# A change to a kernel

A Trainium2 kernel in raw Bass. Each change is traced through the code before it is run; then its result is given, and at the end why.

## The inputs

From the reference program:

~~~python
D_MODEL = 1024
BATCH = 1
SEQ = 1024
DEPTH = 2
DEC_BATCH = 8
DEC_SEQ = 8
PAST_LEN = 4096
PAGE_SIZE = 128
N_META = 16
W_A = D_MODEL // 4
W_B = D_MODEL // 4
W_C = D_MODEL // 2
D_MIX = W_A + W_B + W_C
H_A = 4
BW_A = W_A // H_A
CONV_W = 4
LRU_C = 8.0
HD_B = 64
H_B = W_B // HD_B
LORA_W = 32
LORA_A = 32
GN_EPS = 64e-5
H_C = 8
V_DIM = W_C // H_C
NOPE_DIM = 64
ROPE_DIM = 32
Q_RANK = D_MODEL // 4
KV_RANK = D_MODEL // 4
ROPE_THETA = 10000.0
Q_BLOCK = 128
ATTN_SCALE = (NOPE_DIM + ROPE_DIM) ** -0.5
DN_ALPHA = (2 * DEPTH) ** 0.25
DN_BETA = (8 * DEPTH) ** -0.25
_SEG = (W_A, W_A, W_B, W_B, Q_RANK, KV_RANK, ROPE_DIM, W_C)
D_IN = sum(_SEG)
SPLIT_IDX = tuple(int(i) for i in np.cumsum(_SEG)[:-1])
F32 = jnp.float32
NEG_INF = -1e30
kernel_name = 'hymba_rglru_rwkv7_mla_step'
~~~

The reference program's inputs, by name, type and shape:

~~~text
x_prompt: float32 [1, 1024, 1024]
x_sample: float32 [8, 8, 1024]
cache_ckv: float32 [2, 320, 128, 256]
cache_krope: float32 [2, 320, 128, 32]
state_conv: float32 [2, 8, 3, 256]
state_lru: float32 [2, 8, 256]
state_shift: float32 [2, 8, 256]
state_wkv: float32 [2, 8, 4, 64, 64]
page_table: int32 [8, 32]
meta_tokens: float32 [16, 1024]
w_in: float32 [2, 1024, 2080]
conv_w: float32 [2, 4, 256]
conv_b: float32 [2, 256]
lru_wr: float32 [2, 4, 64, 64]
lru_br: float32 [2, 256]
lru_wi: float32 [2, 4, 64, 64]
lru_bi: float32 [2, 256]
lru_lambda: float32 [2, 256]
rk_mix: float32 [2, 5, 256]
rk_wr: float32 [2, 256, 256]
rk_wk: float32 [2, 256, 256]
rk_wv: float32 [2, 256, 256]
rk_w0: float32 [2, 256]
rk_w1: float32 [2, 256, 32]
rk_w2: float32 [2, 32, 256]
rk_a0: float32 [2, 256]
rk_a1: float32 [2, 256, 32]
rk_a2: float32 [2, 32, 256]
rk_kk: float32 [2, 256]
rk_ka: float32 [2, 256]
rk_rk: float32 [2, 4, 64]
rk_gn_g: float32 [2, 256]
rk_gn_b: float32 [2, 256]
q_norm: float32 [2, 256]
kv_norm: float32 [2, 256]
w_uq: float32 [2, 256, 768]
w_uk: float32 [2, 256, 8, 64]
w_uv: float32 [2, 256, 8, 64]
w_out: float32 [2, 1024, 1024]
ln_g: float32 [2, 1024]
ln_b: float32 [2, 1024]
~~~

## The kernel

This version passes the check below. Parts that the changes do not touch are left out, as marked.

~~~python
from contextlib import ExitStack
import numpy as np
import concourse.bass as bass
from concourse import mybir
F32 = mybir.dt.float32
I32 = mybir.dt.int32
U32 = mybir.dt.uint32
ALU = mybir.AluOpType
ACT = mybir.ActivationFunctionType
AX = mybir.AxisListType.X
P = 128
DEPTH = 2
# ... lines 13 to 16 left out
NB, TS = 8, 8
# ... lines 18 to 20 left out
G = T // NG
GP = TP - 2 * G
WA = 256
CW = 4
LRU_C = 8.0
H_B, HD = 4, 64
# ... lines 27 to 29 left out
R = 256
# ... lines 31 to 42 left out
CH = 32
# ... lines 44 to 48 left out
for _n, _w in (("conv_w", 2 * CW), ("conv_b", 2), ("br", 2), ("bi", 2), ("lam", 2), ("mix", 10),
# ... lines 50 to 53 left out
C_ID, C_MX, C_ME, C_MS, C_MI, C_B32, C_ONE, C_GT, C_CAUS = range(9)
C_SQ = 9 * P
C_ROPE = C_SQ
C_ROW = C_ROPE + T
C_NEW = C_ROW + RT
C_EPS = C_NEW + 2 * TS
# ... lines 60 to 62 left out
def constants():
# ... lines 64 to 75 left out
    for n, m in enumerate(sq):
# ... lines 77 to 146 left out
        def sem(name, per_layer=True):
            if name not in named:
                named[name] = ctx.enter_context(nc.semaphore(name))
                if per_layer:
                    m.layer_sems.append(named[name].num)
            return named[name]
        m.sem = sem
        m.psum = ctx.enter_context(nc.psum_tensor("psum", [P, 8, 512], F32))
        m.bank = [m.psum[:, i, :] for i in range(8)]
# ... lines 156 to 187 left out
def project_block(nc, m):
    sem, layer, const = m.sem, m.layer, m.const
# ... lines 190 to 229 left out
    with nc.Block() as block:
# ... lines 231 to 341 left out
        def _(act):
# ... lines 343 to 345 left out
            nc.scalar.activation(lam[:, 1, :], lam[:, 0, :], ACT.Exp, scale=-1.0).then_inc(s_lam, 1)
            act.wait_ge(s_c8, 1)
            nc.scalar.activation(lam[:, 3, :], lam[:, 2, :], ACT.Ln).then_inc(s_lam, 1)
            for job, i in Z_JOBS:
                name = Z_TILES[i]
                if job == "z":
# ... lines 352 to 354 left out
                    for n in range(NG):
                        src = bank[n][:, 0:G]
                        w = G if n < 2 else GP
                        if name[0] == "g":
                            if (n, i) == (0, Z_TILES.index("g6")):
                                act.wait_ge(s_m2, 2)
                            last = nc.scalar.activation(mixed[:, b, span(n)], src, ACT.Silu)
                        elif name == "kr":
                            last = nc.scalar.copy(kr[64:P, span(n)], bank[n][64:P, 0:G])
                        elif name[:-1] in sq:
                            if (name, n) == ("ckv1", 0):
                                act.wait_ge(s_kr, 1)
                            nc.scalar.copy({"cq": cq, "ckv": ckv}[name[:-1]][:, b, span(n)], src)
                            last = nc.scalar.activation(sq[name[:-1]][:, b, span(n)], src, ACT.Square)
                        else:
# ... lines 370 to 373 left out
                            last = nc.scalar.copy(to[:, b, off + n * G:off + n * G + w], src[:, 0:w])
                            if n == 2:
                                last = nc.scalar.copy(smpl, src[:, GP:G].rearrange("p (s t) -> p s t", s=NB))
# ... lines 377 to 383 left out
                if job == "tanh":
                    act.wait_ge(s_c8, 6)
                    act.wait_ge(s_auxe, 12)
                    for b in range(2):
                        nc.scalar.activation(th[:, b, :], r_sb[:, b, :], ACT.Tanh,
                                             scale=c8[:, 1, b:b + 1]).then_inc(s_tanh, 1)
                if job == "exp":
                    act.wait_ge(s_tanh, 2)
                    for b in range(2):
                        nc.scalar.activation(r_sb[:, b, :], r_sb[:, b, :], ACT.Exp,
                                             scale=c8[:, 0, b:b + 1]).then_inc(s_exp, 1)
# ... lines 395 to 398 left out
                if job == "norm":
                    for n in range(NG):
# ... lines 401 to 404 left out
                        nc.scalar.activation(root[:, k % 2, :], aux[(AUX_AT[job, i] + n) % 2][:, 0:G], ACT.Sqrt,
                                             scale=1.0 / R, bias=const[:, C_EPS:C_EPS + 1]).then_inc(s_auxe, 1)
        @block.vector
        def _(dve):
# ... lines 409 to 429 left out
            for b in range(2):
                dve.wait_ge(s_ze, b + 1)
                for tap in range(CW):
                    w = par(m, "conv_w", 2 * tap + b)
                    for out, src in ((xc[:, b, 0:TP], ua[:, b, tap:tap + TP]),
                                     (smp(xc[:, b, :]), ua_s[b][:, :, tap:tap + TS])):
                        if tap == 0:
                            ins = nc.vector.tensor_scalar(out, src, w, par(m, "conv_b", b), ALU.mult, ALU.add)
                        else:
                            ins = nc.vector.scalar_tensor_tensor(out, src, w, out, ALU.mult, ALU.add)
# ... lines 440 to 466 left out
            for i, name in enumerate(("ckv", "cq")):
# ... lines 468 to 489 left out
BESIDE = {
    "prod": [("low", 1, 0), ("read", -1, 0), ("proj", 1, 0), ("norm", -2, 0)],
    "n2": [("proj", 1, 1), ("lora", 1, 0), ("write", -1, 0)],
    "z1": [("read", -1, 1), ("proj", 1, 2), ("decay", 1, 0), ("centre", -2, 0)],
    "z2": [("write", -1, 1), ("sums", 1, 0), ("finish", -2, 0)],
    "z3": [("read", -1, 2), ("keys_norm", 1, 0)],
    "mid": [("write", -1, 2), ("gate", -2, 0)],
    "zf": [("read", -1, 3), ("unit", 1, 0), ("keys_decay", 1, 0)],
    "wu": [("write", -1, 3), ("out", -1, 0), ("flip", 1, 0)],
    "wt": [("bonus", 1, 0), ("mix", 2, 0)]}
FRONT = [("mix", 0), ("low", 0), ("proj", 0), ("proj", 1), ("proj", 2), ("lora", 0), ("decay", 0), ("sums", 0),
         ("keys_norm", 0), ("unit", 0), ("keys_decay", 0), ("flip", 0), ("bonus", 0)]
RWKV_ORDER = [(f, 0, k) for f, k in FRONT] + [("mix", 1, 0)]
for _t in range(RT + 2):
    for _s in SOLVE:
        RWKV_ORDER += [(_n, _t + _d, _k) for _n, _d, _k in [(_s, 0, 0)] + BESIDE[_s] if 0 <= _t + _d < RT]
def rwkv_weights(m):
    w = Memory()
    w.rkw, w.w1, w.w2 = carve(m.work[:, X_AT + DK * T:], (2, 3, WA), (2, 2 * LORA), (2, WA))
    w.prow, w.s_in = carve(m.work[:, W_AT[1] + 8 * Z_COLS - 8 * Z_AT[Z_LOADS[-2]]:W_AT[0]], (7, WA), (NB, 2, HD))
    return w
def rwkv_block(nc, m):
    sem, layer, const = m.sem, m.layer, m.const
    s_ld = m.s_ld
    m.s_wq, m.s_wk, m.s_wuv = sem("s_wq"), sem("s_wk"), sem("s_wuv")
    s_fold = sem("s_fold")
    s_gnt = sem("s_gnt")
    s_mix = sem("s_mix")
    s_lo1 = sem("s_lo1")
    s_lo1e = sem("s_lo1e")
    s_rkv = sem("s_rkv")
    s_rkve = sem("s_rkve")
    s_lo2 = sem("s_lo2")
    s_lo2e = sem("s_lo2e")
    s_sg = sem("s_sg")
    s_kk = sem("s_kk")
    s_cum = sem("s_cum")
    s_p = sem("s_p2")
    s_sq = sem("s_sq2")
    s_ss = sem("s_ss")
    s_rn = sem("s_rn")
    s_keys = sem("s_keys")
    s_hat = sem("s_hat")
    s_fl = sem("s_fl")
    s_fle = sem("s_fle")
    s_bon = sem("s_bon")
    s_bv = sem("s_bv")
    s_pe = {k: sem("s_pe_" + k) for k in SOLVE}
    s_x = sem("s_x")
    s_pow = {k: sem("s_pow_" + k) for k in ("n2", "n4", "n8")}
    s_turn = {k: sem("s_turn_" + k) for k in ("n2", "n4", "z3")}
    s_akv = sem("s_akv")
    s_z = sem("s_z2")
    s_mid = sem("s_mid")
    s_wu = sem("s_wu")
    s_wte = sem("s_wte")
    s_rd = sem("s_rd")
    s_u = sem("s_u")
    s_wr = sem("s_wr")
    s_state = sem("s_state")
    s_o2 = sem("s_o2")
    s_ob = sem("s_ob")
    s_var = sem("s_var2")
    s_gr = sem("s_gr")
    s_nb = sem("s_nb")
    s_xh = sem("s_xh")
    s_on = sem("s_on")
    s_of = sem("s_of")
# ... lines 558 to 563 stand in the diff
     bbkm, rk, sc4, na, btkt, rt, bk, bv, pc, net, nd, z, n2, n2t, n4, n4t, n8, zt, mid, wu, wt, u, ob, stats,
     mv, nb, xh, on) = carve(
        m.work[:, 0:X_AT + DK * T], (2, 2, 2 * LORA), (1 + NB, 2, HD), (2, 2, HD),
        (2,), (10,), (2, P), (3, 2, P), (2, P), (WA,), (WA,), (3, WA), (2 * WA,), (WA,), (WA,), (4, WA), (WA,), (WA,),
        (2, H_B), (2, WA), (WA,), (H_B,), (2, 2, WA), (2, WA), (WA,), (3, 2, WA), (3, WA),
        (3, 2, P // CH), (H_B, CH), (H_B, CH), (5, H_B, CH), *([(H_B, CH)] * 7), (2, 2, 2 * P), (2, 2 * P),
        (2, P), (WA,), (H_B, 6), (H_B, 4), (H_B,), (WA,), (WA,))
    fm, X = carve(m.work[:, X_AT + DK * T + 2262:], (2, 2, 4 * P), (2, H_B, P))
    ident = const[:, 0:P]
    LOGD = 0.5 * float(np.exp(-0.5))
    C4 = P // CH
    def sqc(n):
        return const[:, n * P:(n + 1) * P]
    mask_x = sqc(C_MX)
    mask_e = const[:, C_ME * P:C_ME * P + CH]
    ident_c = const[:, C_ME * P + CH:C_ME * P + 2 * CH]
    def heads(x):
        return x.rearrange("p (h j) -> p h j", h=H_B)
    def per_head(x):
        return x.rearrange("p (h o) -> p h o", o=1).to_broadcast([P, H_B, HD])
    def flat(x):
        return x.rearrange("p a b -> p (a b)")
    def four(x):
        return x.rearrange("p (o n) -> p o n", o=1).to_broadcast([P, H_B, CH])
    def prm(n):
        return prow[:, n, :]
    def head(hf, p):
        return slice((2 * hf + p) * HD, (2 * hf + p + 1) * HD)
    def rows(c):
        return slice(CH * c, CH * (c + 1))
    NP_CH = -(-TP // CH)
    def chunk(t, c):
        return t * C4 + c if t < RT_P else NP_CH + (t - RT_P) * C4 + c
    def steps(t):
        if t >= RT_P:
            return [range(C4)]
        return [range(c, c + 1) for c in range(C4) if chunk(t, c) < NP_CH]
    def steps_to(t):
        return sum(len(steps(i)) for i in range(t))
    def state_in(q):
        return s_run[:, q % 2] if q < NP_CH else s_in[:, q - NP_CH]
    def state_out(q):
        return s_run[:, (q + 1) % 2] if q < NP_CH - 1 else s_out[:, q - NP_CH + 1]
    def run(stages):
        for stage, t, k in RWKV_ORDER:
            if stage in stages:
                stages[stage](t, k)
    N_LD = 16 * 6
    with nc.Block() as block:
        @block.sync
        def _(sp):
            pw = prompt_weights(m)
            for k in range(2):
                sp.dma_start(pw.wuq[:, k], m.wuq[layer, :, k].rearrange("p (h n) -> p h n", h=H_C)).then_inc(m.s_wq, 16)
            sp.dma_start(pw.wuk, m.wuk[layer]).then_inc(m.s_wk, 16)
            sp.dma_start(pw.wuv, m.wuv[layer]).then_inc(m.s_wuv, 16)
            sp.wait_ge(s_state, steps_to(RT) + 1)
            sp.dma_start(m.o_wkv[layer], s_out).then_inc(s_sto, 16)
            sp.wait_ge(s_sto, 16)
        @block.gpsimd
        def _(pool):
            half = const[:, C_EPS + 1:C_EPS + 2].to_broadcast([P, H_B])
            def keys_norm(t, _):
                pool.wait_ge(s_ss, t + 1)
                nc.gpsimd.tensor_tensor(ss[:, 1, :], ss[:, 0, :], half, ALU.pow).then_inc(s_rn, 1)
            def norm(t, _):
                pool.wait_ge(s_var, t + 1)
                nc.gpsimd.tensor_tensor(mv[:, :, 3], mv[:, :, 2], half, ALU.pow).then_inc(s_gr, 1)
            run({"keys_norm": keys_norm, "norm": norm})
        @block.tensor
        def _(pe):
            bank = m.bank
            def low(t, _):
                pe.wait_ge(s_fold, 1)
                if t >= 1:
                    pe.wait_ge(s_fle, 2 * t)
                for n in range(2):
                    for k in range(2):
                        last = nc.tensor.matmul(bank[7][0:2 * LORA, 0:P], wl[:, n, k, :],
                                                m.ub[:, k, 1 - n + t * P:1 - n + (t + 1) * P],
                                                start=n == 0 and k == 0, stop=n == 1 and k == 1)
                last.then_inc(s_lo1, 1)
            def proj(t, n):
                pe.wait_ge(s_mix, t + 1)
                if t >= 1:
                    pe.wait_ge(s_x, 3 * t - 2)
                if n == 2:
                    pe.wait_ge(s_rkve, 3 * t + 1)
                i = (1, 0, 2)[n]
                for k in range(2):
                    last = nc.tensor.matmul(bank[2 + n % 2][:, 0:WA], xm[:, i, k, :], rkw[:, k, i, :], start=k == 0, stop=k == 1)
                last.then_inc(s_rkv, 1)
            def lora(t, _):
                pe.wait_ge(s_lo1e, t + 1)
                for i in range(2):
                    last = nc.tensor.matmul(bank[7][:, i * WA:(i + 1) * WA], tw[0:LORA + 1, i, :], w2[0:LORA + 1, i, :],
                                            start=True, stop=True)
                last.then_inc(s_lo2, 1)
# ... lines 662 to 669 stand in the diff
                                            sqc(C_B32)[:, 0:P:CH], start=True, stop=True)
                last.then_inc(s_cum, 1)
            def flip(t, _):
                pe.wait_ge(s_keys, t + 1)
                if t >= 3:
                    pe.wait_ge(s_ofe, t - 2)
                for hf in range(2):
                    for i, x in enumerate((na[:, t % 2, 0], rt, btkt[:, 0], btkt[:, 1])):
                        last = nc.tensor.transpose(bank[(7, 2)[hf]][:, i * P:(i + 1) * P], x[:, hf * P:(hf + 1) * P],
                                                   ident)
                    last.then_inc(s_fl, 1)
            def prod(t, _):
                pe.wait_ge(s_fle, 2 * t + 2)
                for hf in range(2):
                    for i in range(2):
                        for c in range(C4):
                            for p in range(2):
                                f = fm[64 * p:64 * p + 64, t % 2, hf]
                                at = hf * P + i * 2 * CH
                                last = nc.tensor.matmul(
                                    bank[2 + p][rows(c), at:at + 2 * CH],
                                    f[:, (2 + i) * P + CH * c:(2 + i) * P + CH * (c + 1)],
                                    f[:, 0:2 * P].rearrange("p (e n) -> p e n", e=2)[:, :, rows(c)],
                                    start=True, stop=True)
                last.then_inc(s_pe["prod"], 1)
            def small(t, bank_, lhs, rhs):
                for g in range(H_B):
                    for c in range(C4):
                        last = nc.tensor.matmul(bank_[rows(c), g * CH:(g + 1) * CH], lhs[rows(c), g, 0:CH],
                                                rhs[rows(c), g, 0:CH], start=True, stop=True)
                return last
            def squares(t, _):
                pe.wait_ge(s_x, 3 * t + 2)
                if t >= 1:
                    pe.wait_ge(s_wu, t)
                    pe.wait_ge(s_wte, t)
                small(t, bank[5], X[:, t % 2], nd).then_inc(s_pe["n2"], 1)
                for hf in range(2):
                    for p in range(2):
                        for c in range(C4):
                            last = nc.tensor.matmul(bank[6][rows(c), head(hf, p)],
                                                    X[rows(c), t % 2, 2 * p + hf, 2 * CH:3 * CH],
                                                    v_sb[rows(c), t % 3, head(hf, p)], start=True, stop=True)
                last.then_inc(s_pe["n2"], 1)
            def z1(t, _):
                pe.wait_ge(s_turn["n2"], t + 1)
                pe.wait_ge(s_pow["n2"], t + 1)
                small(t, bank[5], n2t, n2).then_inc(s_pe["z1"], 1)
                pe.wait_ge(s_x, 3 * t + 3)
                pe.wait_ge(s_akv, t + 1)
                small(t, bank[6], n2, z[:, 0]).then_inc(s_pe["z1"], 1)
            def z2(t, _):
                pe.wait_ge(s_turn["n4"], t + 1)
                pe.wait_ge(s_pow["n4"], t + 1)
                small(t, bank[5], n4t, n4).then_inc(s_pe["z2"], 1)
                pe.wait_ge(s_z, 4 * t + 1)
                small(t, bank[6], n4, z[:, 1]).then_inc(s_pe["z2"], 1)
            def z3(t, _):
                pe.wait_ge(s_pow["n8"], t + 1)
                pe.wait_ge(s_z, 4 * t + 2)
                small(t, bank[6], n8, z[:, 2]).then_inc(s_pe["z3"], 1)
            def middle(t, _):
                pe.wait_ge(s_turn["z3"], t + 1)
                pe.wait_ge(s_x, 3 * t + 1)
                small(t, bank[5], net, zt).then_inc(s_pe["mid"], 1)
            def zf(t, _):
                pe.wait_ge(s_mid, t + 1)
# ... lines 737 to 775 left out
            def write(t, k):
# ... lines 777 to 783 left out
                for i, c in enumerate(steps(t)[k]):
                    if i >= 1:
                        pe.wait_ge(s_wr, chunk(t, c))
                    for hf in range(2):
                        for p in range(2):
                            out = bank[4][64 * p:64 * p + 64, i * P + hf * HD:i * P + (hf + 1) * HD]
                            nc.tensor.matmul(out, bk[rows(c), t % 3, 0, head(hf, p)],
                                             u[rows(c), hf, p * HD:(p + 1) * HD], start=True, stop=False)
                            last = nc.tensor.matmul(out, bk[rows(c), t % 3, 1, head(hf, p)],
                                                    v_sb[rows(c), t % 3, head(hf, p)], start=False, stop=True)
                    last.then_inc(s_wr, 1)
            def out(t, _):
                pe.wait_ge(s_u, steps_to(t + 1))
                for hf in range(2):
                    for i in range(2):
                        for p in range(2):
                            for c in [c for g in steps(t) for c in g]:
                                x = u[rows(c), hf, p * HD:(p + 1) * HD] if i == 0 else \
                                    v_sb[rows(c), t % 3, head(hf, p)]
                                last = nc.tensor.matmul(bank[p][rows(c), P + hf * HD:P + (hf + 1) * HD],
                                                        X[rows(c), t % 2, 2 * p + hf, (2 * i + 1) * CH:(2 * i + 2) * CH],
                                                        x, start=False, stop=i == 1, skip_group_check=True)
                last.then_inc(s_o2, 1)
            def gate(t, _):
                pe.wait_ge(s_on, t + 1)
                pe.wait_ge(s_lo2e, min(t + 4, RT))
                for k in range(2):
                    last = nc.tensor.transpose(bank[7][:, k * P:(k + 1) * P], on[:, k * P:(k + 1) * P], ident)
                last.then_inc(s_of, 1)
            pe.wait_ge(s_ld, N_LD)
            for k in range(2):
                last = nc.tensor.transpose(bank[4][:, k * P:(k + 1) * P], prow[:, 6, k * P:(k + 1) * P], ident)
            last.then_inc(s_gnt, 1)
            run({"low": low, "proj": proj, "lora": lora, "sums": sums, "flip": flip, "prod": prod, "n2": squares,
                 "z1": z1, "z2": z2, "z3": z3, "mid": middle, "zf": zf, "wu": wus, "wt": wts, "read": read,
                 "write": write, "out": out, "gate": gate})
        @block.scalar
        def _(act):
            bank = m.bank
            def low(t, _):
                act.wait_ge(s_lo1, t + 1)
                nc.scalar.activation(tw[0:LORA, 0, :], bank[7][0:LORA, 0:P], ACT.Tanh)
                nc.scalar.copy(tw[0:LORA, 1, :], bank[7][LORA:2 * LORA, 0:P]).then_inc(s_lo1e, 1)
            def proj(t, n):
                act.wait_ge(s_rkv, 3 * t + n + 1)
                if t >= 1 and n < 2:
                    act.wait_ge(s_bon, t)
                if n == 0:
                    nc.scalar.activation(k_sb, bank[2][:, 0:WA], ACT.Copy,
                                         scale=const[:, C_ROW + t:C_ROW + t + 1]).then_inc(s_rkve, 1)
                if n == 1:
                    nc.scalar.copy(r_sb, bank[3][:, 0:WA]).then_inc(s_rkve, 1)
                if n == 2:
                    if t >= 3:
                        act.wait_ge(s_o2, t - 2)
                    nc.scalar.copy(v_sb[:, t % 3], bank[2][:, 0:WA]).then_inc(s_rkve, 1)
            def lora(t, _):
                act.wait_ge(s_lo2, t + 1)
                if t >= 1:
                    act.wait_ge(s_sg, t)
                nc.scalar.activation(wa, bank[7], ACT.Tanh, scale=0.5).then_inc(s_lo2e, 1)
            def sums(t, _):
                act.wait_ge(s_kk, t + 1)
                for h in range(H_B):
                    last = nc.scalar.activation(heads(sqj)[:, h], heads(kk)[:, h], ACT.Square,
                                                accum_out=ss[:, 0, h:h + 1])
                last.then_inc(s_sq, 1)
# ... lines 851 to 859 stand in the diff
                for hf in range(2):
                    act.wait_ge(s_fl, 2 * t + hf + 1)
                    if t >= 2 and hf == 0:
                        act.wait_ge(s_rd, 2 * steps_to(t - 1))
                    nc.scalar.copy(fm[:, t % 2, hf, :], bank[(7, 2)[hf]]).then_inc(s_fle, 1)
            def bonus_(t, _):
                act.wait_ge(s_bon, t + 1)
                if t >= 3:
                    act.wait_ge(s_on, t - 2)
                for h in range(H_B):
                    last = nc.scalar.activation(heads(bv[:, t % 3])[:, h], heads(v_sb[:, t % 3])[:, h], ACT.Copy,
                                                scale=sc4[:, h:h + 1])
                last.then_inc(s_bv, 1)
            def take(name, after, to, done):
                def stage(t, _):
                    act.wait_ge(s_pe[name], after(t))
                    nc.scalar.copy(flat(to), bank[5][:, 0:P]).then_inc(done, 1)
                return stage
            first_of_two = lambda t: 2 * t + 1
            def squares(t, _):
                act.wait_ge(s_pe["n2"], 2 * t + 1)
                nc.scalar.copy(flat(n2), bank[5][:, 0:P]).then_inc(s_pow["n2"], 1)
                act.wait_ge(s_pe["n2"], 2 * t + 2)
                nc.scalar.copy(na[:, t % 2, 1], bank[6][:, 0:WA]).then_inc(s_akv, 1)
            def wus(t, _):
                act.wait_ge(s_pe["wu"], t + 1)
                if t >= 2:
                    act.wait_ge(s_u, steps_to(t - 1))
                nc.scalar.copy(flat(wu[:, t % 2]), bank[5]).then_inc(s_wu, 1)
            def wts(t, _):
                act.wait_ge(s_pe["wt"], t + 1)
                if t >= 2:
                    act.wait_ge(s_rd, 2 * steps_to(t - 1))
                nc.scalar.copy(wt[:, t % 2], bank[6][:, 0:WA]).then_inc(s_wte, 1)
            def out(t, _):
                act.wait_ge(s_o2, t + 1)
                if t >= 1:
                    act.wait_ge(s_var, t)
                nc.scalar.copy(ob.rearrange("p (f b j) -> p b f j", f=2, b=2),
                               m.psum[:, 0:2, P:2 * P].rearrange("p b (f j) -> p b f j", f=2)).then_inc(s_ob, 1)
            def centre(t, _):
                act.wait_ge(s_nb, t + 1)
                if t >= 1:
                    act.wait_ge(s_on, t)
                for h in range(H_B):
                    last = nc.scalar.activation(heads(xh)[:, h], heads(ob)[:, h], ACT.Identity, scale=mv[:, h, 3:4],
                                                bias=nb[:, h:h + 1])
                last.then_inc(s_xh, 1)
            act.wait_ge(s_ld, N_LD)
            run({"low": low, "proj": proj, "lora": lora, "sums": sums, "flip": flip, "bonus": bonus_, "n2": squares,
                 "z1": take("z1", first_of_two, n4, s_pow["n4"]), "z2": take("z2", first_of_two, n8, s_pow["n8"]),
                 "mid": take("mid", lambda t: t + 1, mid, s_mid), "wu": wus, "wt": wts, "out": out, "centre": centre})
        @block.vector
        def _(dve):
            bank = m.bank
            chain, mark = [0], [0]
            def link(ins):
                chain[0] += 1
                ins.then_inc(s_dve, 1)
                dve.wait_ge(s_dve, chain[0])
            def note(ins):
                chain[0] += 1
                ins.then_inc(s_dve, 1)
                mark[0] = chain[0]
            def noted():
                dve.wait_ge(s_dve, mark[0])
            def gain(i, k):
                a = PF["mix"][0] + 2 * i + k
                return m.pfs[:, a:a + 1]
            def mix(t, _):
                c = t * P
                now, prev = m.ub[:, :, 1 + c:1 + c + P], m.ub[:, :, c:c + P]
                link(nc.vector.tensor_tensor(du, prev, now, ALU.subtract))
                if t >= 1:
                    dve.wait_ge(s_rkv, 3 * t)
                for j, i in enumerate((0, 2, 3)):
                    for k in range(2):
                        last = nc.vector.scalar_tensor_tensor(xm[:, j, k, :], du[:, k, :], gain(i, k), now[:, k, :],
                                                              ALU.mult, ALU.add)
                last.then_inc(s_mix, 1)
            def decay(t, _):
                dve.wait_ge(s_lo2e, t + 1)
                if t >= 1:
                    dve.wait_ge(s_cum, t)
                nc.vector.tensor_scalar(logd, wa[:, 0:WA], 1.0, const[:, C_ROW + t:C_ROW + t + 1], ALU.add, ALU.mult)
                nc.vector.tensor_scalar(sg, wa[:, WA:2 * WA], 1.0, 0.5, ALU.add, ALU.mult).then_inc(s_sg, 1)
                dve.wait_ge(s_rkve, 3 * t + 1)
# ... lines 947 to 952 stand in the diff
                dve.wait_ge(s_sq, t + 1)
                nc.vector.tensor_scalar(ss[:, 0, :], ss[:, 0, :], 1e-24, None, ALU.max).then_inc(s_ss, 1)
                noted()
                note(nc.vector.scalar_tensor_tensor(bbkm[:, 1], bbkm[:, 1], 1.0, k_sb, ALU.add, ALU.mult))
            def unit(t, _):
                dve.wait_ge(s_rn, t + 1)
                dve.wait_ge(s_kk, t + 1)
                link(nc.vector.tensor_tensor(heads(kk), heads(kk), per_head(ss[:, 1, :]), ALU.mult))
                note(nc.vector.tensor_tensor(bbkm[:, 0], kk, sg, ALU.mult))
            def twice(x):
                return x.rearrange("p (o n) -> p o n", o=1).to_broadcast([P, 2, WA])
            def keys_decay(t, _):
                dve.wait_ge(s_p, t + 1)
                if t >= 1:
                    dve.wait_ge(s_fl, 2 * t)
                if t >= 2:
                    dve.wait_ge(s_pe["wu"], t - 1)
                nc.vector.scalar_tensor_tensor(na[:, t % 2, 0], kk, -1.0, dec[:, 2], ALU.mult, ALU.mult)
                nc.vector.tensor_tensor(rt, r_sb, dec[:, 0], ALU.mult)
                noted()
                nc.vector.tensor_tensor(btkt, bbkm, twice(dec[:, 1]), ALU.mult).then_inc(s_keys, 1)
                if t >= 3:
                    dve.wait_ge(s_wr, chunk(t - 2, 0))
                nc.vector.tensor_tensor(bk[:, t % 3], bbkm, twice(dec[:, 3]), ALU.mult).then_inc(s_hat, 1)
            def bonus_(t, _):
                link(nc.vector.tensor_tensor(rk, r_sb, bbkm[:, 1], ALU.mult))
                link(nc.vector.tensor_tensor(rk, rk, prm(4), ALU.mult))
                if t >= 1:
                    dve.wait_ge(s_bv, t)
                nc.vector.tensor_reduce(sc4, heads(rk), AX, ALU.add).then_inc(s_bon, 1)
            def prod(t, _):
                dve.wait_ge(s_pe["prod"], t + 1)
                if t >= 2:
                    dve.wait_ge(s_o2, t - 1)
                both = m.psum[:, 2:4, 0:2 * P].rearrange("p b (f n) -> p b f n", f=2)
                note(nc.vector.tensor_tensor(X[:, t % 2].rearrange("p (b f) n -> p b f n", b=2), both,
                                             mask_x.rearrange("p (a o n) -> p a o n", a=1, o=1)
                                             .to_broadcast([P, 2, 2, P]), ALU.mult))
                if t >= 1:
                    dve.wait_ge(s_pe["mid"], t)
                nc.vector.tensor_tensor(net.rearrange("p (b f) n -> p b f n", b=2), both[:, :, :, 0:CH],
                                        mask_e.rearrange("p (a o n) -> p a o n", a=1, o=1)
                                        .to_broadcast([P, 2, 2, CH]), ALU.mult).then_inc(s_x, 1)
                noted()
                nc.vector.transpose(flat(nd), X[:, t % 2, :, 0:CH]).then_inc(s_x, 1)
                nc.vector.tensor_tensor(z[:, 0], X[:, t % 2, :, 0:CH], four(ident_c), ALU.add).then_inc(s_x, 1)
            def turned(to, src, done):
                nc.vector.transpose(flat(to), flat(src)).then_inc(done, 1)
            def add(zi, name, k):
                dve.wait_ge(s_pe[name], k)
                src = bank[6][:, 0:P].rearrange("p (g n) -> p g n", g=H_B)
                nc.vector.tensor_tensor(z[:, zi + 1], z[:, zi], src, ALU.add).then_inc(s_z, 1)
            def squares(t, _):
                dve.wait_ge(s_pow["n2"], t + 1)
                turned(n2t, n2, s_turn["n2"])
            def z1(t, _):
                dve.wait_ge(s_x, 3 * t + 3)
                dve.wait_ge(s_pow["n4"], t + 1)
                turned(n4t, n4, s_turn["n4"])
                add(0, "z1", 2 * t + 2)
            def z2(t, _):
                dve.wait_ge(s_z, 4 * t + 1)
                add(1, "z2", 2 * t + 2)
            def z3(t, _):
                dve.wait_ge(s_z, 4 * t + 2)
                add(2, "z3", t + 1)
                dve.wait_ge(s_z, 4 * t + 3)
# ... lines 1020 to 1029 left out
                    m.psum[r, 0:2, 0:P].rearrange("p b (f j) -> p b f j", f=2),
                    wu[r, t % 2, :, P:2 * P].rearrange("p f (b j) -> p b f j", b=2), ALU.add).then_inc(s_u, 1)
            def write(t, k):
                if k >= len(steps(t)):
                    return
                n = steps_to(t) + k
                if t >= RT_P:
                    c = (t - RT_P) * C4
                    old = s_in[:, c:c + C4].rearrange("p c h j -> p (c h) j")
                    by = pc[:, t % 3].rearrange("p h (c o) -> p c h o", o=1).to_broadcast([P, C4, 2, HD])
                    link(nc.vector.tensor_tensor(s_in[:, c:c + C4], s_in[:, c:c + C4], by, ALU.mult))
                    dve.wait_ge(s_wr, chunk(t, C4 - 1) + 1)
                    nc.vector.tensor_tensor(s_out[:, 1 + c:1 + c + C4].rearrange("p c h j -> p (c h) j"), old,
                                            bank[4].rearrange("p (c j) -> p c j", j=HD), ALU.add).then_inc(s_state, 1)
                    return
                dve.wait_ge(s_wr, chunk(t, k) + 1)
                q, c = chunk(t, k), steps(t)[k][0]
                for hf in range(2):
                    last = nc.vector.scalar_tensor_tensor(
                        state_out(q)[:, hf, :], state_in(q)[:, hf, :], pc[:, t % 3, hf, c:c + 1],
                        bank[4][:, hf * HD:(hf + 1) * HD], ALU.mult, ALU.add)
                last.then_inc(s_state, 1)
            def norm(t, _):
                dve.wait_ge(s_ob, t + 1)
                for h in range(H_B):
                    last = nc.vector.bn_stats(stats[:, h, :], ob[:, h * HD:(h + 1) * HD])
                link(last)
                for h in range(H_B):
                    last = nc.vector.bn_aggr(mv[:, h, 0:2], stats[:, h, :])
                link(last)
                nc.vector.tensor_scalar(mv[:, :, 2], mv[:, :, 1], GN_EPS, None, ALU.add).then_inc(s_var, 1)
            def centre(t, _):
                dve.wait_ge(s_gr, t + 1)
                nc.vector.scalar_tensor_tensor(nb, mv[:, :, 0], -1.0, mv[:, :, 3], ALU.mult,
                                               ALU.mult).then_inc(s_nb, 1)
            def finish(t, _):
                dve.wait_ge(s_xh, t + 1)
                if t >= 1:
                    dve.wait_ge(s_of, t)
                link(nc.vector.tensor_tensor(on, xh, prm(5), ALU.mult))
                dve.wait_ge(s_bv, t + 1)
                nc.vector.tensor_tensor(on, on, bv[:, t % 3], ALU.add).then_inc(s_on, 1)
            def gate(t, _):
                dve.wait_ge(s_of, t + 1)
                for k in range(2):
                    src = bank[7][:, k * P:(k + 1) * P]
                    if t < RT_P:
                        n = min(P, TP - t * P)
                        y_ = m.mixed[:, 2 + k, t * P:t * P + n]
                        src = src[:, 0:n]
                    else:
                        lo = TP + (t - RT_P) * C4 * TS
                        y_ = m.mixed[:, 2 + k, lo:lo + C4 * TS].rearrange("p (s t) -> p s t", t=TS)
                        src = src.rearrange("p (s t) -> p s t", t=CH)[:, :, 0:TS]
                    last = nc.vector.scalar_tensor_tensor(y_, src, gnb[:, k:k + 1], y_, ALU.add, ALU.mult)
                last.then_inc(s_ofe, 1)
            nc.vector.memset(tw[LORA:LORA + 1, :, :], 1.0)
            nc.vector.memset(s_run[:, 0], 0.0).then_inc(s_state, 1)
            a = PF["mix"][0]
            link(nc.vector.tensor_scalar(rest, m.pfs[:, a:a + 10], -1.0, 1.0, ALU.mult, ALU.add))
            dve.wait_ge(s_ld, N_LD)
            for j, i in enumerate((1, 4)):
                for k in range(2):
                    s = slice(j * LORA, (j + 1) * LORA)
                    nc.vector.tensor_scalar(wl[:, 0, k, s], w1[:, k, s], rest[:, 2 * i + k:2 * i + k + 1], None, ALU.mult)
                    last = nc.vector.tensor_scalar(wl[:, 1, k, s], w1[:, k, s], gain(i, k), None, ALU.mult)
# ... lines 1096 to 1102 stand in the diff
N_FULL = TP // P
LAST = TP - N_FULL * P
PAIRS = H_C // 2
T_ORDER = [7, 0, 6, 1, 5, 2, 4, 3]
STEPS = [(p, t) for p in range(PAIRS - 1) for t in T_ORDER] + [(PAIRS - 1, N_FULL)] + \
        [(PAIRS - 1, t) for t in T_ORDER]
N_STEP = len(STEPS)
FIRST = [N_FULL * p + (p == PAIRS - 1) for p in range(PAIRS)] + [N_STEP]
UNITS_P = [1 if t == N_FULL else 2 for _, t in STEPS]
CHUNKS = [[(0, c) for c in range(N_FULL + 1)] if t == N_FULL else [(h, c) for h in range(2) for c in range(t + 1)]
          for _, t in STEPS]
GROUPS = [[c[a:a + 4] for a in range(0, len(c), 4)] for c in CHUNKS]
START = [("q", 0, 0), ("q", 0, 1), ("q", 0, 2), ("k", 0, 0), ("k", 0, 1), ("k", 0, 2), ("lat", 0, 0),
         ("q", 1, 0), ("q", 1, 1), ("q", 1, 2), ("lat", 1, 0)]
START_BANK = [0, 1, 2, 3, 4, 5, 3, 0, 1, 2, 4]
PIECES = []
for _p in range(PAIRS):
    _h, _s = 2 * (_p + 1), FIRST[_p]
    if _p + 1 < PAIRS:
        PIECES += [(_s, 0, "q", _h, 0), (_s, 1, "q", _h, 1), (_s + 1, 0, "q", _h, 2), (_s + 1, 1, "lat", _h, 0),
                   (_s + 3, 1, "q", _h + 1, 0), (_s + 4, 0, "q", _h + 1, 1), (_s + 4, 1, "q", _h + 1, 2),
                   (_s + 5, 0, "lat", _h + 1, 0), (_s + 5, 1, "k", _p + 1, 0), (_s + 6, 0, "k", _p + 1, 1),
                   (_s + 6, 1, "k", _p + 1, 2)]
    if _p >= 1:
        PIECES += [(_s + 2, 0, "rt", _p - 1, 0), (_s + 2, 1, "norm", _p - 1, 0), (_s + 3, 0, "norm", _p - 1, 1)]
PIECES += [(FIRST[PAIRS - 1] + 3, 1, "turn8", 0, 0), (N_STEP, 1, "rt", PAIRS - 1, 0),
           (N_STEP + 1, 0, "norm", PAIRS - 1, 1), (N_STEP + 1, 1, "norm", PAIRS - 1, 0)]
PIECES.sort(key=lambda x: (x[0], x[1]))
JOBS = START + [x[2:] for x in PIECES]
JOB_AT = {x[0:2]: len(START) + j for j, x in enumerate(PIECES)}
ON_ACT = [sum(1 for x in JOBS[:j] if x[0] in ("q", "k", "lat", "rt")) for j in range(len(JOBS) + 1)]
ON_DVE = [sum(1 for x in JOBS[:j] if x[0] in ("q", "norm", "turn8")) for j in range(len(JOBS) + 1)]
def prompt_weights(m):
    w = Memory()
    w.wuk, w.wuq, w.wuv = carve(m.work[:, PW_AT:], (2, H_C * NOPE), (2, H_C, P), (2, H_C * VD))
    return w
def prompt_block(nc, m):
    sem, layer, const = m.sem, m.layer, m.const
    s_wq, s_wk, s_wuv = m.s_wq, m.s_wk, m.s_wuv
    s_wt = sem("s_wt")
    m.s_pg = [sem(f"s_pg{i}") for i in range(RING)]
    s_v = sem("s_v")
    s_ve = sem("s_ve")
    s_krc = sem("s_krc")
    s_j = sem("s_j")
    s_ja = sem("s_ja")
    s_jd = sem("s_jd")
    s_qr = sem("s_qr")
    m.s_qrep = sem("s_qrep")
    s_s = sem("s_s")
    s_max = sem("s_max")
    s_p = sem("s_p")
    s_pt = sem("s_pt")
    s_pte = sem("s_pte")
    s_o = sem("s_o")
    s_oe = sem("s_oe")
    s_r = sem("s_r")
    s_dve = sem("s_dve3")
    pw = prompt_weights(m)
    wuq, wuk, wuv = pw.wuq, pw.wuk, pw.wuv
    val, kt, qt, pr, pT, rope_t, q8, q8r, o8, turned, mx, sm, rsum, rinv, rs8 = carve(
        m.work[:, 0:WUKT_AT], (RT_P, H_C * VD), (2, 2, T), (2, 2, T),
        (2, 2 * N_FULL * P), (2, 2 * N_FULL * P), (G,), (2, H_C * LAST), (H_C * LAST,), (H_C * VD,), (P,), (4,), (1,),
        (2, 2 * N_FULL), (2, 2 * N_FULL), (2,))
    wukT = at(m.work, WUKT_AT, H_C, R)
    rT = turned[0:2 * N_FULL]
# ... lines 1169 to 1188 left out
    with nc.Block() as block:
# ... lines 1190 to 1207 left out
        def _(pe):
# ... lines 1209 to 1273 left out
            def turn(i, g):
# ... lines 1275 to 1278 left out
                for n, (u, c) in enumerate(GROUPS[i][g]):
# ... lines 1280 to 1309 left out
            for t, (lo, n) in enumerate(Q_TILES):
# ... lines 1311 to 1324 left out
            for i in slots():
                if i < N_STEP:
                    p = STEPS[i][0]
                    if i == FIRST[p]:
                        ready = max(j for j, x in enumerate(JOBS) if x[0] in ("q", "k", "lat") and
# ... lines 1330 to 1351 left out
        def _(act):
# ... lines 1353 to 1372 left out
            def soften(i, u):
# ... lines 1374 to 1376 left out
                nc.scalar.activation(pr[:, i % 2, u * N_FULL * P:u * N_FULL * P + keys(i)], scores_of(i, u), ACT.Exp,
                                     bias=mx[:, 2 * (i % 2) + u:2 * (i % 2) + u + 1], scale=SCALE,
# ... lines 1379 to 1414 left out
        def _(dve):
# ... lines 1416 to 1434 left out
            def norm(j, p, half):
                last = max(i for i, x in enumerate(STEPS) if x[0] == p and x[1] // 4 == half)
# ... lines 1437 to 1452 left out
            def totals(p):
                last = max(i for i, x in enumerate(STEPS) if x[0] == p)
# ... lines 1455 to 1510 left out
TURN_AT = {_j: _i for _i, _j in enumerate(TURNS)}
# ... lines 1512 to 1523 left out
def sample_block(nc, m):
    sem, layer, const = m.sem, m.layer, m.const
# ... lines 1526 to 1571 left out
    with nc.Block() as block:
# ... lines 1573 to 1688 left out
        def _(act):
# ... lines 1690 to 1694 left out
            for u in range(NU):
                nc.scalar.activation(pown[:, u, :], pown[:, u, :], ACT.Exp, bias=negm[:, u:u + 1], scale=SCALE,
# ... lines 1697 to 1699 left out
            def exps(n):
# ... lines 1701 to 1704 left out
                nc.scalar.activation(pr.rearrange("p (j a n) -> p a j n", j=KEYS, a=SW),
                                     m.psum[:, 0:SW, 0:KEYS * CH].rearrange("p a (j n) -> p a j n", j=KEYS), ACT.Exp,
                                     bias=neg, scale=SCALE, accum_out=lsum[:, n:n + 1]).then_inc(s_e, 1)
                nc.scalar.activation(alpha[:, n:n + 1], before(n), ACT.Exp, bias=neg, scale=-1.0).then_inc(s_al, 1)
# ... lines 1709 to 1799 left out
def output_block(nc, m):
    sem, layer, const = m.sem, m.layer, m.const
# ... lines 1802 to 1828 left out
    with nc.Block() as block:
        @block.sync
        def _(sp):
            for t, (lo, n) in enumerate(TOK_TILES):
# ... lines 1833 to 1847 left out
        def _(pe):
# ... lines 1849 to 1859 left out
            for t, (lo, n) in enumerate(TOK_TILES):
# ... lines 1861 to 1873 left out
        def _(act):
            for t, (lo, n) in enumerate(TOK_TILES if more else []):
# ... lines 1876 to 1881 left out
        def _(pool):
            for t, (lo, n) in enumerate(TOK_TILES):
# ... lines 1884 to 1890 left out
        def _(dve):
# ... lines 1892 to 1897 left out
            for t, (lo, n) in enumerate(TOK_TILES):
# ... lines 1899 to 1917 left out
                link(nc.vector.tensor_scalar(h[0:n, b, :], h[0:n, b, :], mv[0:n, b, 0:1], mv[0:n, b, 3:4],
                                             ALU.subtract, ALU.mult))
                nc.vector.tensor_tensor(h[0:n, b, :], h[0:n, b, :], lnr[0:n, 0, :], ALU.mult).then_inc(s_gain, 1)
BLOCKS = [project_block, rwkv_block, prompt_block, sample_block, output_block]
def kernel(**inputs):
# ... lines 1923 to 1942 left out
    def lru(i):
        w = _np.zeros((P, 2, 2, P), f32)
        for g, name in enumerate(("lru_wr", "lru_wi")):
# ... lines 1946 to 1998 left out
    conv = r["o_conv"].transpose(0, 3, 4, 2, 1).reshape(L, 1 + NB, CW - 1, WA)
    lru_h = r["o_lru"].transpose(0, 3, 2, 1).reshape(L, 1 + NB, WA)
    shift = r["o_shift"].transpose(0, 3, 2, 1).reshape(L, 1 + NB, WA)
# ... lines 2002 to 2008 left out
~~~

## The check

Each version is built for the chip and then run in the instruction-level simulator with its race detector on. The run must end, and the outputs must be finite and agree with the reference within bounds. A version can fail by a data race, a semaphore race, a deadlock, NaN or inf, wrong values, a read of memory that it has not written, or a refusal by the build. The simulator fills memory that was never written with NaN and refuses most reads of bytes that still belong to an earlier tile. The race detector takes semaphore waits and drains, with what follows from them, as order. Queue order serves between TensorE's matmuls and transposes, except in the row-tile case below; on another engine it does not order a compute instruction's write after an earlier compute instruction's read, whatever the distance. It also counts as data races, when nothing orders them, two engines on one PSUM bank and 32-partition quadrant, reads included; two matmuls from different row tiles of one tiling mode into one bank and quadrant; and two Pool instructions in which different Q7 cores both read or both write the same 16 partitions, the cores being counted from each operand's start partition. A wait on an engine's compute instruction covers its earlier compute instructions. Most reads of SBUF or PSUM bytes last written under another tensor's name are refused, padding included.

## Change 1, to the kernel above

~~~diff
--- before.py
+++ after.py
@@ -558,6 +558,7 @@
     s_ofe = sem("s_ofe")
     s_dve = sem("s_dve2")
     s_sto = sem("s_sto2")
+    s_strict = sem("s_strict")
     rw = rwkv_weights(m)
     rkw, w1, w2, prow, s_in = rw.rkw, rw.w1, rw.w2, rw.prow, rw.s_in
     (wl, s_out, s_run, gnb, rest, du, xm, tw, r_sb, k_sb, v_sb, wa, sg, logd, dec, kk, sqj, ss,
@@ -662,8 +663,8 @@
             def sums(t, _):
                 pe.wait_ge(s_sg, t + 1)
                 pe.wait_ge(s_rkve, 3 * t + 3)
-                for i, c in enumerate((C_MI, C_MS, C_GT)):
-                    nc.tensor.matmul(bank[2 + i // 2][:, (i % 2) * WA:(i % 2 + 1) * WA], sqc(c), logd,
+                for i, c in enumerate((C_MI, C_GT)):
+                    nc.tensor.matmul(bank[2 + i][:, 0:WA], sqc(c), logd,
                                      start=True, stop=True)
                 for k in range(2):
                     last = nc.tensor.matmul(bank[3][:, WA + 4 * k:WA + 4 * k + 4], logd[:, k * P:(k + 1) * P],
@@ -851,9 +852,11 @@
                 act.wait_ge(s_cum, t + 1)
                 if t >= 1:
                     act.wait_ge(s_hat, t)
-                for i, (src, sign) in enumerate(((bank[2][:, 0:WA], -1.0), (bank[2][:, 0:WA], 1.0),
-                                                 (bank[2][:, WA:2 * WA], -1.0), (bank[3][:, 0:WA], -1.0))):
+                for i, src, sign in ((0, bank[2][:, 0:WA], -1.0), (1, bank[2][:, 0:WA], 1.0),
+                                     (3, bank[3][:, 0:WA], -1.0)):
                     nc.scalar.activation(dec[:, i, :], src, ACT.Exp, scale=sign * LOGD)
+                act.wait_ge(s_strict, t + 1)
+                nc.scalar.activation(dec[:, 2, :], dec[:, 2, :], ACT.Exp, scale=-LOGD)
                 nc.scalar.activation(pc[:, t % 3], bank[3][:, WA:WA + 8].rearrange("p (k c) -> p k c", k=2), ACT.Exp,
                                      scale=-LOGD).then_inc(s_p, 1)
             def flip(t, _):
@@ -947,6 +950,9 @@
                 if t >= 1:
                     dve.wait_ge(s_sq, t)
                 nc.vector.tensor_tensor(kk, k_sb, prm(2), ALU.mult).then_inc(s_kk, 1)
+            def sums(t, _):
+                dve.wait_ge(s_cum, t + 1)
+                nc.vector.tensor_tensor(dec[:, 2], bank[2][:, 0:WA], logd, ALU.subtract).then_inc(s_strict, 1)
             def keys_norm(t, _):
                 dve.wait_ge(s_sg, t + 1)
                 note(nc.vector.scalar_tensor_tensor(bbkm[:, 1], sg, -1.0, prm(3), ALU.add, ALU.mult))
@@ -1096,7 +1102,7 @@
             last.then_inc(s_fold, 1)
             dve.wait_ge(s_gnt, 1)
             nc.vector.tensor_copy(gnb, bank[4][:, 0:2 * P:P])
-            run({"mix": mix, "decay": decay, "keys_norm": keys_norm, "unit": unit, "keys_decay": keys_decay,
+            run({"mix": mix, "sums": sums, "decay": decay, "keys_norm": keys_norm, "unit": unit, "keys_decay": keys_decay,
                  "bonus": bonus_, "prod": prod, "n2": squares, "z1": z1, "z2": z2, "z3": z3, "zf": zf, "read": read,
                  "write": write, "norm": norm, "centre": centre, "finish": finish, "gate": gate})
 Q_TILES = [(t * P, min(P, TP - t * P)) for t in range(RT_P)]
~~~

### Trace

1. The diff, hunk by hunk.
- Hunk 1: a new semaphore `s_strict`, made through `sem`, so it joins `m.layer_sems` like the others.
- Hunk 2: the TensorE stage `sums` drops the `C_MS` matmul. `C_MI` still goes to `bank[2][:, 0:WA]`, `C_GT` to `bank[3][:, 0:WA]`. Columns `WA:2*WA` of bank 2 are no longer written here.
- Hunk 3: the ScalarE exponentials read bank 2 twice (into `dec[:, 0]`, `dec[:, 1]`) and bank 3 once (into `dec[:, 3]`), then wait on `s_strict` and exponentiate `dec[:, 2]` in place.
- Hunk 4: a new VectorE stage `sums` waits on `s_cum`, reads `bank[2][:, 0:WA]` and `logd`, writes `dec[:, 2]`, increments `s_strict`.
- Hunk 5: that stage is registered in the VectorE `run` table.

2. TensorE destinations. Old loop: i = 0 gave bank 2 columns 0:256, i = 1 gave bank 2 columns 256:512, i = 2 gave bank 3 columns 0:256. New loop: i = 0 gives `bank[2][:, 0:256]` from `C_MI`, i = 1 gives `bank[3][:, 0:256]` from `C_GT`. Both surviving products land where they landed before. The two small matmuls into bank 3 columns 256:260 and 260:264 are untouched, and `last.then_inc(s_cum, 1)` still sits on the final one, so `s_cum` reads t + 1 after tile t. No wait was removed with the dropped matmul. Does anything still read bank 2 columns 256:512 expecting the `C_MS` product? The only reader in the diff was the old third exponential, which is gone. `flip` later rewrites those columns with its own transposes.

3. Operands of the new VectorE instruction. `tensor_tensor(dec[:, 2], bank[2][:, 0:WA], logd, ALU.subtract)` has one PSUM input and one SBUF input, each 128 partitions by 256 fp32, and an SBUF output of the same shape (`dec` is carved as `(4, WA)`). The Trainium skill's page "PSUM — Partial Sum Buffer" allows VectorE at most one tensor input from PSUM; this instruction has exactly one. `logd` is written by VectorE `decay`; TensorE `sums` waits `s_sg` at t + 1, an increment on the instruction after the `logd` write, and `s_cum` follows from it, so the read of `logd` is ordered through `dve.wait_ge(s_cum, t + 1)`. The intended value is inclusive sum minus the current row; the contents of `C_MI` and `C_MS` are in lines left out.

4. Who reads bank 2 after `s_cum` rises? Tile t = 0:
- ScalarE: `act.wait_ge(s_cum, 1)`, then `activation(dec[:, 0, :], bank[2][:, 0:WA], ACT.Exp, ...)` and `activation(dec[:, 1, :], bank[2][:, 0:WA], ...)`.
- VectorE: `dve.wait_ge(s_cum, 1)`, then `tensor_tensor(dec[:, 2], bank[2][:, 0:WA], logd, ...)`.
Both engines read bank 2, all 128 partitions, hence all four quadrants. Before the change ScalarE was the only reader in this window.

5. Is either read ordered after the other at t = 0? `FRONT` runs `("decay", 0), ("sums", 0), ("keys_norm", 0), ("unit", 0), ("keys_decay", 0)`.
- VectorE read after the ScalarE reads: before `sums`, VectorE has waited only on `s_dve`, `s_ld`, `s_gnt`, `s_lo2e` at 1, `s_rkve` at 1 and `s_cum` at 1. All of these rise before ScalarE starts the exponentials. The increment that covers the exponentials is `s_p`, which VectorE first awaits in `keys_decay`, three stages later.
- ScalarE reads after the VectorE read: `act.wait_ge(s_strict, t + 1)` is placed after the `for` loop, so of this stage's instructions it holds back only the in-place exponential and the `pc` activation. The `def` line of this ScalarE stage is not printed; its name does not appear in the printed ScalarE `run` table, so it is called from inside another stage. Any stage that reaches it earlier than a wait on `s_kk`, `s_sq`-side work or `s_cum` carries nothing from the new instruction: `s_kk` is incremented in VectorE `decay`, before `sums`. An order would need a ScalarE wait on a VectorE increment later than `sums` and earlier than `keys_decay` (which waits `s_p`), or on another engine's increment that follows from one: those VectorE increments are `s_strict`, `s_ss` and `s_dve`. `s_ss` is awaited by Pool, whose `s_rn` VectorE alone awaits, `s_dve` by VectorE, and ScalarE awaits `s_strict` only after its bank 2 reads.
So neither read is ordered after the other. The check counts two engines on one bank and quadrant as a data race, reads included, and the Trainium skill's page "PSUM — Partial Sum Buffer" reports a collision error for a ScalarE read against a VectorE read on the same bank and quadrant. This is a race at t = 0 of the first layer, with no dependence on timing.

6. Later tiles. In `BESIDE`, `sums` for tile t + 1 sits beside `z2` of tile t. For tile 1, both engines wait `s_cum` at 2; ScalarE also waits `s_hat` at 1, raised in VectorE `keys_decay(0)`, which precedes VectorE `sums(1)`. That wait orders nothing about the new read. The last tile has the same shape with `s_cum` at RT. The pair recurs on every tile.

7. Counts on `s_strict`. VectorE adds 1 per `sums` stage, and `RWKV_ORDER` holds `sums` once per tile: once in `FRONT`, then for `_t + 1 < RT`. ScalarE waits t + 1. One incrementing instruction per value leaves each wait a single source.

8. Deadlock? VectorE `sums(0)` needs `s_cum` at 1; TensorE `sums(0)` needs `s_sg` at 1 (VectorE `decay(0)`, earlier) and `s_rkve` at 3 (ScalarE `proj(0, 2)`, earlier). ScalarE then needs `s_strict` at 1, from that VectorE stage. If the exponentials are called within ScalarE `sums` ahead of the squares, `s_sq` comes after `s_strict`, and VectorE awaits `s_sq` at 1 in `keys_norm(0)`, after `sums(0)`. The chain runs forward only.

9. The SBUF side of `dec[:, 2]`. The in-place exponential waits `s_strict`; `keys_decay` reads it after `s_p`, whose activation follows the exponential. The write in `sums(t + 1)` follows the VectorE read in `keys_decay(t)` on the same engine, so it needs a semaphore: `flip(t)` on TensorE waits `s_keys` at t + 1, on an instruction after that read, and TensorE issues `sums(t + 1)` later, so `s_cum` at t + 2 follows from it. The ScalarE exponential of tile t is covered by `s_p` in `keys_decay(t)`. The overwrite of bank 2 by `flip(t)` waits `s_keys`, which covers the earlier VectorE read. `logd` rewritten in `decay(t + 1)` follows VectorE's `link` waits in `unit(t)`, which cover `sums(t)`.

10. Weighing. The build has legal operands and one extra semaphore. Counts agree, no cycle forms, and the `dec[:, 2]` traffic is ordered. The one fault is step 5: ScalarE and VectorE both read bank 2 released by the same `s_cum` value, with the `s_strict` wait placed too late to separate them. It is unordered on every schedule and is met on the first tile, ahead of any comparison of values. The forecast is a data race on PSUM bank 2.

Verdict before the run: it fails with a data race (chance of passing: 4 in 100).

### Result

The version failed with a data race.

~~~text
PsumBankConflict: PSUM bank conflict (core 0): Activation READ(psum) and the earlier DVE READ(psum) both use PSUM bank 2, partitions 0-31, and nothing orders them: the earlier instruction is DVE instruction #99 and engine Activation is only synchronized with DVE instructions through #98.
Prior Instruction I-5623 : DVE TensorTensor wait:S[s_cum]>=1 out=[dt.float32@work_set+5772:[[31800, 128], [1, 256]]] in=[dt.float32@psum_set+1024:[[4096, 128], [1, 256]], dt.float32@work_set+5004:[[31800, 128], [1, 256]]] op=AluOpType.subtract  update:S[s_strict]++1
Current Instruction I-4923 : ACT Activation wait:S[s_cum]>=1 out=[dt.float32@work_set+5260:[[31800, 128], [1, 256]]] in=[dt.float32@psum_set+1024:[[4096, 128], [1, 256]], 0, -0.3032653298563167, 0] func=ActivationFunctionType.Exp 
~~~

## Trying a fix

Step 5 found this. DVE #99, I-5623, is the new subtract reading bank 2; I-4923 is the first `Exp`, and Activation is synchronized only through #98. Placing `act.wait_ge(s_strict, t + 1)` ahead of the bank 2 reads orders them; ScalarE already needs that count, and the three exponentials between the two places carry no increment, so moving it adds no dependency cycle.

~~~diff
--- before.py
+++ after.py
@@ -853,8 +853,8 @@
                 if t >= 1:
                     act.wait_ge(s_hat, t)
+                act.wait_ge(s_strict, t + 1)
                 for i, src, sign in ((0, bank[2][:, 0:WA], -1.0), (1, bank[2][:, 0:WA], 1.0),
                                      (3, bank[3][:, 0:WA], -1.0)):
                     nc.scalar.activation(dec[:, i, :], src, ACT.Exp, scale=sign * LOGD)
-                act.wait_ge(s_strict, t + 1)
                 nc.scalar.activation(dec[:, 2, :], dec[:, 2, :], ACT.Exp, scale=-LOGD)
                 nc.scalar.activation(pc[:, t % 3], bank[3][:, WA:WA + 8].rearrange("p (k c) -> p k c", k=2), ACT.Exp,
~~~

Every ScalarE read of bank 2 now follows the VectorE subtract of its tile, and VectorE touches the bank again only after `s_p`. No increment lies between the old and new place of the wait, so no cycle arises. `dec[:, 2]` and `logd` stay ordered by steps 3 and 9. The remaining risk is in left-out lines: `C_MI` minus the row must equal the old `C_MS` sum, and a hidden hazard could surface. Chance of passing: 90 in 100.

The patched version passed the check.

The pass confirms the wait's new place in the simulator; the patched version was not run on a chip. It cures the fault and keeps the change whole. It gives up one overlap: the exponential from `bank[3][:, 0:WA]`, which needs no such order, now waits too. The forecast's "Every ScalarE read of bank 2 now follows the VectorE subtract of its tile" is false: `nc.scalar.copy(v_sb[:, t % 3], bank[2][:, 0:WA])` precedes it.

## Why change 1 failed

The rule, stated by the check: two engines on one bank and quadrant need an order, reads included. In the kernel before the change ScalarE alone read bank 2 between `s_cum` and `s_p`, so the shared release by `s_cum` was harmless.

A chip would be harmed whenever the two reads overlap: the Trainium skill's page "PSUM — Partial Sum Buffer" reports a collision error and wrong read data for a ScalarE read against a VectorE read (not run for this kernel).

The trace in hindsight. Step 5 decided it, and its finding holds. One of its remarks is false: that the exponentials belong to a ScalarE stage whose `def` line is not printed and which is called from inside another stage. The lines in the diff, 851 to 858, directly follow `last.then_inc(s_sq, 1)`, so they are the tail of ScalarE `sums`, which is printed and stands in the `run` table. The case that step 8 supposes, exponentials ahead of the squares, therefore does not occur: `s_sq` is raised by the squares, ahead of the `s_strict` wait, and the chain still runs forward. The verdict is untouched, since ScalarE `sums` begins with a wait on `s_kk`, raised in VectorE `decay` just ahead of the subtract. Step 3 left the contents of `C_MI` and `C_MS` open. The patched version's pass settles the values in the simulator, within the check's bounds.

To carry over. When a change adds a second engine's read of a PSUM bank, list every access that another engine may make to the same bank and 32-partition quadrant in that window, whichever semaphore releases it. Check that each such pair is ordered one way or the other: the wait must stand before the later engine's access to the bank, not merely before its use of the derived SBUF result.
